# Smaller weight and scratch pools, a smaller DMA descriptor scratch, and an added block of accumulate DMAs and Vector reductions in the second FFN

A Trainium2 kernel in Tile, reviewed for correctness before it was run.

## The reference

~~~python
import jax, jax.numpy as jnp
from jax import lax
import numpy as np
D_MODEL = 1024
BATCH = 1
SEQ = 512
DEPTH = 1
CHUNK = 64
POOL_WINDOWS = (2, 4, 8, 16)
N_POOL_GROUPS = len(POOL_WINDOWS)
POOL_WIDTH = D_MODEL // 2
POOL_GROUP_DIM = POOL_WIDTH // N_POOL_GROUPS
SSM_HEAD_DIM = 64
SSM_WIDTH = 3 * D_MODEL // 2
SSM_HEADS = SSM_WIDTH // SSM_HEAD_DIM
SSM_GROUPS = 4
SSM_STATE = 128
CONV_WIDTH = 4
MIX_WIDTH = POOL_WIDTH + SSM_WIDTH
CONV_CHANNELS = SSM_WIDTH + 2 * SSM_GROUPS * SSM_STATE
IN_PROJ_WIDTH = POOL_WIDTH + SSM_WIDTH + CONV_CHANNELS + SSM_HEADS
D_FF = 2816
FFN_RES_WEIGHT = 0.5
N_SUBLAYERS = 3
NORM_EPS = 1e-5
kernel_name = "hybrid_pool_ssd_macaron_adaln_block"
def rmsnorm(x, g):
    xf = x.astype(jnp.float32)
    y = xf * lax.rsqrt(jnp.mean(xf * xf, axis=-1, keepdims=True) + NORM_EPS)
    return (y * g.astype(jnp.float32)).astype(x.dtype)
def modulate(h, shift, scale):
    return h * (1.0 + scale[:, None, :]) + shift[:, None, :]
def swiglu(h, w_in, w_out):
    a, b = jnp.split(h @ w_in, 2, axis=-1)
    return (jax.nn.silu(a) * b) @ w_out
def pool_mixer(u, w_pool, pool_scale):
    b, s, _ = u.shape
    ug = u.reshape(b, s, N_POOL_GROUPS, POOL_GROUP_DIM).astype(jnp.float32)
    cs = jnp.cumsum(ug, axis=1)
    t = jnp.arange(s)
    means = []
    for gi, w in enumerate(POOL_WINDOWS):
        csg = cs[:, :, gi]
        lo = jnp.pad(csg, ((0, 0), (w, 0), (0, 0)))[:, :s]
        cnt = jnp.minimum(t + 1, w).astype(jnp.float32)[None, :, None]
        means.append((csg - lo) / cnt)
    pooled = (jnp.stack(means, axis=2) - ug).astype(u.dtype)
    mixed = jnp.einsum('bsgc,gcd->bsgd', pooled, w_pool)
    return mixed.reshape(b, s, POOL_WIDTH) * pool_scale
def causal_depthwise_conv(u, w, bias):
    ch = u.shape[-1]
    y = lax.conv_general_dilated(u, w[:, None, :].astype(u.dtype), window_strides=(1,),
                                 padding=[(CONV_WIDTH - 1, 0)],
                                 dimension_numbers=('NWC', 'WIO', 'NWC'),
                                 feature_group_count=ch)
    return y + bias
def segsum(a):
    L = a.shape[-1]
    cs = jnp.cumsum(a, axis=-1)
    diff = cs[..., :, None] - cs[..., None, :]
    mask = jnp.tril(jnp.ones((L, L), dtype=bool))
    return jnp.where(mask, diff, -jnp.inf)
def ssd_chunked(xs, dt, A, Bm, Cm):
    b, s, h, p = xs.shape
    g, n = Bm.shape[2], Bm.shape[3]
    r = h // g
    c = s // CHUNK
    xd = (xs.astype(jnp.float32) * dt[..., None]).reshape(b, c, CHUNK, g, r, p)
    a = (dt * A).reshape(b, c, CHUNK, g, r)
    a = jnp.moveaxis(a, 2, -1)
    Bc = Bm.astype(jnp.float32).reshape(b, c, CHUNK, g, n)
    Cc = Cm.astype(jnp.float32).reshape(b, c, CHUNK, g, n)
    a_cs = jnp.cumsum(a, axis=-1)
    scores = jnp.einsum('bclgn,bcmgn->bcglm', Cc, Bc)
    M = scores[:, :, :, None] * jnp.exp(segsum(a))
    y_diag = jnp.einsum('bcgrlm,bcmgrp->bclgrp', M, xd)
    decay_states = jnp.moveaxis(jnp.exp(a_cs[..., -1:] - a_cs), -1, 2)
    states = jnp.einsum('bcmgn,bcmgrp->bcgrpn', Bc, xd * decay_states[..., None])
    chunk_decay = jnp.exp(a_cs[..., -1])
    def step(carry, inp):
        st, dec = inp
        return carry * dec[..., None, None] + st, carry
    init = jnp.zeros((b, g, r, p, n), jnp.float32)
    _, prev = lax.scan(step, init, (jnp.moveaxis(states, 1, 0), jnp.moveaxis(chunk_decay, 1, 0)))
    prev = jnp.moveaxis(prev, 0, 1)
    decay_out = jnp.moveaxis(jnp.exp(a_cs), -1, 2)
    y_off = jnp.einsum('bclgn,bcgrpn->bclgrp', Cc, prev) * decay_out[..., None]
    return (y_diag + y_off).reshape(b, s, h, p)
def hybrid_mixer(h, w_in, w_pool, pool_scale, conv_w, conv_b, dt_bias, a_log, d_skip, ssm_norm_g, w_out):
    b, s, _ = h.shape
    proj = h @ w_in
    i0 = POOL_WIDTH
    i1 = i0 + SSM_WIDTH
    i2 = i1 + CONV_CHANNELS
    u_pool, z, xbc, dt_raw = jnp.split(proj, [i0, i1, i2], axis=-1)
    y_pool = pool_mixer(u_pool, w_pool, pool_scale)
    xbc = jax.nn.silu(causal_depthwise_conv(xbc, conv_w, conv_b))
    xs, Bm, Cm = jnp.split(xbc, [SSM_WIDTH, SSM_WIDTH + SSM_GROUPS * SSM_STATE], axis=-1)
    xs = xs.reshape(b, s, SSM_HEADS, SSM_HEAD_DIM)
    Bm = Bm.reshape(b, s, SSM_GROUPS, SSM_STATE)
    Cm = Cm.reshape(b, s, SSM_GROUPS, SSM_STATE)
    dt = jax.nn.softplus(dt_raw.astype(jnp.float32) + dt_bias.astype(jnp.float32))
    A = -jnp.exp(a_log.astype(jnp.float32))
    y = ssd_chunked(xs, dt, A, Bm, Cm) + d_skip.astype(jnp.float32)[:, None] * xs.astype(jnp.float32)
    y = y.reshape(b, s, SSM_WIDTH) * jax.nn.silu(z.astype(jnp.float32))
    yg = y.reshape(b, s, SSM_GROUPS, SSM_WIDTH // SSM_GROUPS)
    yg = yg * lax.rsqrt(jnp.mean(yg * yg, axis=-1, keepdims=True) + NORM_EPS)
    y_ssm = (yg.reshape(b, s, SSM_WIDTH) * ssm_norm_g.astype(jnp.float32)).astype(h.dtype)
    return jnp.concatenate([y_pool, y_ssm], axis=-1) @ w_out
def setup_inputs(seed: int = 0) -> dict:
    key = jax.random.key(seed)
    ks = jax.random.split(key, 24)
    f32 = jnp.float32
    nrm = lambda k, shape, scale: jax.random.normal(k, shape, f32) * scale
    dt0 = jnp.exp(jax.random.uniform(ks[14], (DEPTH, SSM_HEADS), f32, np.log(1e-3), np.log(1e-1)))
    return {
        "x": nrm(ks[0], (BATCH, SEQ, D_MODEL), 1.0),
        "c": nrm(ks[1], (BATCH, D_MODEL), 1.0),
        "w_ada": nrm(ks[2], (DEPTH, D_MODEL, N_SUBLAYERS * 3 * D_MODEL), 0.5 * D_MODEL ** -0.5),
        "b_ada": nrm(ks[3], (DEPTH, N_SUBLAYERS * 3 * D_MODEL), 0.01),
        "norm_g": 1.0 + nrm(ks[4], (DEPTH, N_SUBLAYERS, D_MODEL), 0.02),
        "ffn1_in": nrm(ks[5], (DEPTH, D_MODEL, 2 * D_FF), D_MODEL ** -0.5),
        "ffn1_out": nrm(ks[6], (DEPTH, D_FF, D_MODEL), D_FF ** -0.5),
        "w_in": nrm(ks[7], (DEPTH, D_MODEL, IN_PROJ_WIDTH), D_MODEL ** -0.5),
        "w_pool": nrm(ks[8], (DEPTH, N_POOL_GROUPS, POOL_GROUP_DIM, POOL_GROUP_DIM), POOL_GROUP_DIM ** -0.5),
        "pool_scale": 1.0 + nrm(ks[9], (DEPTH, POOL_WIDTH), 0.02),
        "conv_w": nrm(ks[10], (DEPTH, CONV_WIDTH, CONV_CHANNELS), CONV_WIDTH ** -0.5),
        "conv_b": nrm(ks[11], (DEPTH, CONV_CHANNELS), 0.01),
        "dt_bias": dt0 + jnp.log(-jnp.expm1(-dt0)),
        "a_log": jnp.log(jax.random.uniform(ks[12], (DEPTH, SSM_HEADS), f32, 1.0, 16.0)),
        "d_skip": 1.0 + nrm(ks[13], (DEPTH, SSM_HEADS), 0.1),
        "ssm_norm_g": 1.0 + nrm(ks[15], (DEPTH, SSM_WIDTH), 0.02),
        "w_out": nrm(ks[16], (DEPTH, MIX_WIDTH, D_MODEL), MIX_WIDTH ** -0.5),
        "ffn2_in": nrm(ks[17], (DEPTH, D_MODEL, 2 * D_FF), D_MODEL ** -0.5),
        "ffn2_out": nrm(ks[18], (DEPTH, D_FF, D_MODEL), D_FF ** -0.5),
        "final_g": 1.0 + nrm(ks[19], (D_MODEL,), 0.02),
    }
def reference(x, c, w_ada, b_ada, norm_g, ffn1_in, ffn1_out, w_in, w_pool, pool_scale, conv_w, conv_b,
              dt_bias, a_log, d_skip, ssm_norm_g, w_out, ffn2_in, ffn2_out, final_g):
    bsz = c.shape[0]
    for layer in range(DEPTH):
        mod = (jax.nn.silu(c) @ w_ada[layer] + b_ada[layer]).reshape(bsz, N_SUBLAYERS, 3, D_MODEL)
        shift, scale, gate = mod[:, :, 0], mod[:, :, 1], mod[:, :, 2]
        h = modulate(rmsnorm(x, norm_g[layer, 0]), shift[:, 0], scale[:, 0])
        x = x + FFN_RES_WEIGHT * gate[:, 0, None, :] * swiglu(h, ffn1_in[layer], ffn1_out[layer])
        h = modulate(rmsnorm(x, norm_g[layer, 1]), shift[:, 1], scale[:, 1])
        mix = hybrid_mixer(h, w_in[layer], w_pool[layer], pool_scale[layer], conv_w[layer], conv_b[layer],
                           dt_bias[layer], a_log[layer], d_skip[layer], ssm_norm_g[layer], w_out[layer])
        x = x + gate[:, 1, None, :] * mix
        h = modulate(rmsnorm(x, norm_g[layer, 2]), shift[:, 2], scale[:, 2])
        x = x + FFN_RES_WEIGHT * gate[:, 2, None, :] * swiglu(h, ffn2_in[layer], ffn2_out[layer])
    return rmsnorm(x, final_g)
_first_inputs = setup_inputs
def setup_inputs(seed=0):
    import zlib
    import numpy as np
    out = dict(_first_inputs(seed))
    spreads = {}
    factors = {'b_ada': 4.56,
     'norm_g': 6.261,
     'pool_scale': 25.795,
     'conv_b': 64.0,
     'd_skip': 26.32,
     'ssm_norm_g': 64.0,
     'final_g': 8.214}
    for name, (base, spread) in spreads.items():
        noise = np.random.default_rng([zlib.crc32(name.encode()), seed]).standard_normal(out[name].shape)
        drawn = base * np.exp(spread * noise) if base else spread * noise
        out[name] = __import__('jax').numpy.asarray(drawn.astype(out[name].dtype))
    for name, factor in factors.items():
        out[name] = (out[name] * factor).astype(out[name].dtype)
    return out
_drawn_inputs = setup_inputs
def setup_inputs(seed=0):
    import zlib
    import numpy as np
    out = dict(_drawn_inputs(seed))
    spreads = {}
    factors = {'pool_scale': 56.937,
     'd_skip': 45.957,
     'ssm_norm_g': 66.26,
     'final_g': 22.959,
     'ffn2_in': 5.563,
     'ffn2_out': 5.541}
    for name, (base, spread) in spreads.items():
        noise = np.random.default_rng([zlib.crc32(name.encode()), seed]).standard_normal(out[name].shape)
        drawn = base * np.exp(spread * noise) if base else spread * noise
        out[name] = __import__('jax').numpy.asarray(drawn.astype(out[name].dtype))
    for name, factor in factors.items():
        out[name] = (out[name] * factor).astype(out[name].dtype)
    return out
~~~

## The kernel before

This version passed the check below.

Parts that the change does not touch are left out, as marked.

~~~python
from contextlib import ExitStack
import numpy as np
import concourse.bass as bass
import concourse.tile as tile
from concourse import mybir
F32 = mybir.dt.float32
F32R = mybir.dt.float32r
I32 = mybir.dt.int32
AF = mybir.ActivationFunctionType
ALU = mybir.AluOpType
PSUM = bass.MemoryType.PSUM
P = 128
NT = 512
HT = 256
KD = 8
NPAIR = 22
PORTIONS = ((0, 8), (8, 16), (16, 22))
NHEAD = 24
NG = 4
NCHK = 4
EPS = 1e-5
NSTART = 3
LATE1 = 2
LATE2 = 2
MLATE = 5
SPREAD1, SPREAD2, SPREAD3 = 3.6, 1.8, 2.4
RING = 5
RAW = 3
AHEAD = 3
NBIG = 50
NSQ = 2
NTMP = 8
PREADA = 5
PUMPS = (6, 1)
WARM = 22
WARM1 = 0
WARM2 = 3
WARM3 = 2
BOOST = 2
SUMS_IN = 1
TURN = 7
FILL_IN = 6
SPREAD_IN = 4
LAST_KS = (10, 11, 12, 3, 2, 1, 0, 13, 14, 15)
ORDER = 'd0 B0 C0 x0 x1 x2 B1 z4 C1 x3 z5 x4 x5 B2 z6 C2 x6 z7 x7 x8 z8 z9 B3 C3 x9 z10 x10 x11 z11 p3 p2 p1 p0'
STARTS = (6, 9, 12.0, 13.25, 16.75, 18, 22, 24, 27, 29, 31, 33)
HEAD = 0.0
STAGES = (0.75, 2, 3, 4)
SUMS, NORM = 4.75, 6
EVAC = 1
DT = (1.5, 1.5, 2, 4)
POOLS = (36, 34, 33, 33)
FULL = (0, NT)
HALF_A, HALF_B = (0, HT), (HT, NT)
C_C = 0
C_BADA = 8
C_NG = C_BADA + 72
C_FG = C_NG + 24
C_CW = C_FG + 8
C_CB = C_CW + 80
C_PS = C_CB + 20
C_SG = C_PS + 4
C_DS = C_SG + 12
C_DTB = C_DS + 12
C_AL = C_DTB + NHEAD
C_ID = C_AL + NHEAD
NVEC = C_ID + P
K_TRI = 0
K_MASK = 128
K_CNT = 256
K_SEL = 282
NCONST = K_SEL + NHEAD
class Weights:
    def __init__(self, nc, pool, units, big):
        self.nc, self.pool, self.units, self.big = nc, pool, units, big
        self.raw, self.split = [], []
        self.first, self.ring = [0], [0]
        for _, count, _, extra in units:
            self.first.append(self.first[-1] + count)
            self.ring.append(self.ring[-1] + (not extra))
        self.at = self.done = 0
        self.unit = -1
        self.auto = False
    def load(self, upto):
        while len(self.raw) < min(upto, len(self.units)):
            ap, count, width, _ = self.units[len(self.raw)]
            raw = self.pool.tile([P, KD * P], F32, name="w_raw", tag="w_raw", bufs=RAW)
            self.nc.sync.dma_start(out=raw[:, :count * width], in_=ap)
            self.raw.append(raw)
    def ensure(self, upto, between=None):
        nc = self.nc
        while len(self.split) < min(upto, len(self.units)):
            i = len(self.split)
            _, count, width, extra = self.units[i]
            self.load(i + 1)
            raw, self.raw[i] = self.raw[i], None
            parts = []
            step = NT if extra else KD * P
            for c in range(0, count * width, step):
                n = min(step, count * width - c)
                if extra:
                    hi, lo = self.big(F32R), self.big(F32R)
                else:
                    hi = self.pool.tile([P, KD * P], F32R, name="w_hi", tag="w_hi", bufs=RING)
                    lo = self.pool.tile([P, KD * P], F32R, name="w_lo", tag="w_lo", bufs=RING)
                r = raw[:, c:c + n]
                nc.scalar.copy(out=hi[:, :n], in_=r)
                if between:
                    between()
                nc.vector.tensor_tensor(out=lo[:, :n], in0=r, in1=hi[:, :n].bitcast(F32), op=ALU.subtract)
                parts += [(hi[:, j:j + width], lo[:, j:j + width]) for j in range(0, n, width)]
            self.split.append(parts)
    def fill(self, more=0):
# ... lines 114 to 116 left out
        want = min(self.unit + 1 + AHEAD + more, len(self.units))
        while len(self.split) < want and self.ring[len(self.split) + 1] - self.ring[used] <= RING:
            self.ensure(len(self.split) + 1)
        self.load(min(self.unit + AHEAD + RAW + more, len(self.split) + RAW))
    def next(self, hold=False):
        if self.first[self.unit + 1] == self.at:
            if not hold:
# ... lines 124 to 129 left out
        return part
    def take(self, n, hold=False):
        return [self.next(hold) for _ in range(n)]
    def release(self, n, fill=True):
# ... lines 134 to 136 left out
class Norm:
    def __init__(self, blk, sub):
        self.blk, self.sub, self.rs = blk, sub, {}
        self.h = [None] * KD
    def scale(self, k):
        pass
    def sums(self, sl):
# ... lines 144 to 151 left out
class Final(Norm):
    def scale(self, k):
        xs = self.blk.x[:, k, slice(*HALF_B)]
        self.blk.nc.scalar.activation(out=xs, in_=xs, func=AF.Copy, scale=self.blk.vec[:, C_FG + k:C_FG + k + 1])
    def finish(self):
        blk, nc = self.blk, self.blk.nc
# ... lines 158 to 175 left out
        V = nc.vector
# ... lines 177 to 180 left out
        for j, i in ((0, 0), (0, 1), (1, 0), (1, 1)):
            o = blk.big()
            if i:
                nc.scalar.activation(out=o, in_=banks[j][i], func=AF.Copy, scale=y[:, j:j + 1])
            else:
                V.tensor_scalar(out=o, in0=banks[j][i], scalar1=y[:, j:j + 1], scalar2=None, op0=ALU.mult)
            stores.append((blk.a["out1"][j * P:(j + 1) * P, i * NT:(i + 1) * NT], o))
        for dst, o in stores:
            nc.sync.dma_start(out=dst, in_=o)
    def apply(self, sl, k):
        blk = self.blk
        o = blk.x[:, k, slice(*sl)]
        blk.nc.vector.scalar_tensor_tensor(out=o, in0=o, scalar=blk.vec[:, C_FG + k:C_FG + k + 1], in1=self.rs[sl],
                                           op0=ALU.mult, op1=ALU.mult)
        blk.nc.sync.dma_start(out=blk.a["out0"][:, k, :], in_=o)
class Block:
    def __init__(self, ctx, tc, a):
        self.tc, self.nc, self.a = tc, tc.nc, a
        self.sb = ctx.enter_context(tc.tile_pool(name="sb", bufs=1))
        self.ps = ctx.enter_context(tc.tile_pool(name="ps", bufs=1, space=PSUM))
        self.W = Weights(self.nc, self.sb, self.plan(), self.big)
    def big(self, dt=F32):
        return self.sb.tile([P, NT], dt, name="big", tag="big", bufs=NBIG)
    def tmp(self, dt=F32):
        return self.sb.tile([P, NT], dt, name="tmp", tag="tmp", bufs=NTMP)
    def sq(self):
        return self.sb.tile([P, NT], F32, name="sq", tag="sq", bufs=NSQ)
    def bank(self, tag="mm"):
        return self.ps.tile([P, NT], F32, name="ps_" + tag, tag="all", bufs=8)
# ... lines 210 to 213 left out
    def plan(self):
        a = self.a
        u = [(a["w1s"][k], 2 * NSTART, P, False) for k in range(KD)]
        def stream(ap):
            n = ap.shape[1] // P
            for t in range(0, n, KD):
                e = min(t + KD, n)
                u.append((ap[:, t * P:e * P], e - t, P, False))
        def ffn(f, first):
            for pi, (p0, p1) in enumerate(PORTIONS):
                for t in range(2 * max(p0, first), 2 * p1):
                    u.append((a["ffn%d_in" % f][t], KD, P, False))
                stream(a["ffn%d_out%d" % (f, pi)])
        def halves(ap):
# ... lines 228 to 230 left out
        for kind, i in self.mixer_order():
            if kind == "in":
                u.append((a["w_in"][i], KD, P, False))
            elif kind != "dt" and i == 0:
                stream(a["w_out" + kind[3:]])
        halves(a["ffn2_inH"])
# ... lines 237 to 239 left out
    def mixer_order():
        def tile(name):
            kind, i = name[0], int(name[1:])
            return ("dt", 0) if kind == "d" else ("in", {"p": 0, "z": 4, "x": 16, "B": 28, "C": 32}[kind] + i)
        return ([tile(n) for n in ORDER.split()] + [("outA", m) for m in range(KD)]
                + [("outB", m) for m in range(MLATE)])
    def mm3(self, ps, w, act, sl, first, last):
        hi, lo = w
        ahi, alo = act
        s = slice(*sl)
        o = ps[0:hi.shape[1], 0:sl[1] - sl[0]]
        T = self.nc.tensor
        T.matmul(o, lhsT=hi, rhs=ahi[:, s], start=first, stop=False)
        T.matmul(o, lhsT=hi, rhs=alo[:, s], start=False, stop=False)
        T.matmul(o, lhsT=lo, rhs=ahi[:, s], start=False, stop=last)
    def product(self, ps, ws, acts, sl=FULL, mid=None):
        for k, act in enumerate(acts):
            if mid:
                mid(k / len(acts))
            self.mm3(ps, ws[k] if ws else self.W.next(), act, sl, k == 0, k == len(acts) - 1)
    def split(self, src, hi, lo, sl=FULL, pool=False):
        s = slice(*sl)
        n = sl[1] - sl[0]
        self.nc.scalar.copy(out=hi[:, s], in_=src[:, :n])
        eng = self.nc.gpsimd if pool else self.nc.vector
        eng.tensor_tensor(out=lo[:, s], in0=src[:, :n], in1=hi[:, s].bitcast(F32), op=ALU.subtract)
    def accumulate(self, acc, q):
        self.nc.gpsimd.tensor_tensor(out=acc, in0=acc, in1=q, op=ALU.add)
    def inv_root(self, v, y, t, u):
        V = self.nc.vector
# ... lines 270 to 284 left out
    def root_tiles(self, n):
        return [self.sb.tile([P, NCHK], F32, name="root", tag="root", bufs=8)[:, :n] for _ in range(4)]
    def roots(self, accs, sl, count):
# ... lines 288 to 291 left out
        v, y, t, u = self.root_tiles(n)
        self.nc.vector.tensor_scalar(out=v, in0=ps[:, 0:n], scalar1=1.0 / count, scalar2=EPS,
                                     op0=ALU.mult, op1=ALU.add)
        self.inv_root(v, y, t, u)
        return y
    def spread(self, y):
        n = y.shape[1]
        ps = self.bank()
        for j in range(n):
            self.nc.tensor.matmul(ps[:, j * P:(j + 1) * P], lhsT=y[:, j:j + 1].broadcast_to([P, P]), rhs=self.ident,
                                  start=True, stop=True)
        return ps[:, :n * P]
    def square_into(self, src, sl, acc, first):
        s = slice(*sl)
        if first:
            self.nc.scalar.activation(out=acc[:, s], in_=src, func=AF.Square)
            return
        q = self.sq()[:, :sl[1] - sl[0]]
        self.nc.scalar.activation(out=q, in_=src, func=AF.Square)
        self.accumulate(acc[:, s], q)
    def ada_load(self, k):
        ws = []
        for q in range(4):
            w = self.big()
            self.nc.sync.dma_start(out=w, in_=self.a["ada0"][k, q])
            ws.append(w)
        self.W.load(k + 1)
# ... lines 319 to 329 left out
    def ada_turn(self, k, row):
# ... lines 331 to 333 left out
        for j in range(2):
            r = row[:, j * P:(j + 1) * P]
            nc.tensor.transpose(out=pt[:, j * P:(j + 1) * P], in_=r, identity=self.ident)
        nc.vector.tensor_reduce(out=m, in_=pt[:, :HT].rearrange("p (j q r) -> p j q r", j=2, r=32)[:, :, :, 0],
                                axis=mybir.AxisListType.X, op=ALU.add)
        nc.vector.scalar_tensor_tensor(out=self.gs[:, 0, k:k + 1], in0=self.mod[:, 1, k:k + 1],
                                       scalar=self.ng[:, 0, k:k + 1], in1=self.gb[:, k:k + 1],
                                       op0=ALU.mult, op1=ALU.add)
        nc.vector.tensor_tensor(out=m[:, 0:1], in0=m[:, 0:1], in1=self.bada[:, 0, k:k + 1], op=ALU.add)
    def ada_rest(self):
        nc, V = self.nc, self.nc.vector
        steps = [(j, h, q) for j in (2, 4, 3, 5, 7, 6, 8) for h in range(2) for q in range(KD)]
        ws = {}
        def load(i):
            if i < len(steps):
                j, h, q = steps[i]
                ws[i] = self.big()
                nc.sync.dma_start(out=ws[i], in_=self.a["ada"][j - 2, h, q])
        def finish(j):
            m = self.mod[:, j, :]
            V.tensor_tensor(out=m, in0=m, in1=self.bada[:, j, :], op=ALU.add)
            sub, typ = divmod(j, 3)
            if typ == 1:
                V.scalar_tensor_tensor(out=self.gs[:, sub, :], in0=m, scalar=1.0, in1=self.ng[:, sub, :],
                                       op0=ALU.add, op1=ALU.mult)
            elif typ == 2 and sub != 1:
                V.tensor_scalar(out=m, in0=m, scalar1=0.5, scalar2=None, op0=ALU.mult)
        for i in range(PREADA):
            load(i)
        acc = turn = late = None
        for i, (j, h, q) in enumerate(steps):
            load(i + PREADA)
            if late and self.pumps > late[1]:
                finish(late[0])
                late = None
            if turn and self.pumps > turn[1]:
                self.ada_row(*turn[0])
                if turn[0][1] == 1:
                    late = turn[0][0], self.pumps
                turn = None
            if q == 0:
                acc = self.big()
                V.tensor_scalar(out=acc, in0=ws.pop(i), scalar1=self.sc[:, q:q + 1], scalar2=None, op0=ALU.mult)
            else:
                V.scalar_tensor_tensor(out=acc, in0=ws.pop(i), scalar=self.sc[:, q:q + 1], in1=acc,
                                       op0=ALU.mult, op1=ALU.add)
# ... lines 380 to 391 left out
    def ada_row(self, j, h, acc):
# ... lines 393 to 399 left out
        for i in range(4):
            o = 64 * h + 16 * i
            nc.sync.dma_start(out=self.mod[o:o + 16, j, :],
                                in_=row[32 * i:32 * i + 1, 0:P].rearrange("o (p k) -> o p k", k=KD))
    def pump(self, n):
# ... lines 405 to 407 left out
    def modulate(self, sub, k, sl, rs, h, pool):
        nc = self.nc
        n = sl[1] - sl[0]
        s = slice(*sl)
        gs, shift = self.gs[:, sub, k:k + 1], self.mod[:, 3 * sub, k:k + 1]
        hi, lo = h[k]
        t = self.tmp()[:, :n]
        if pool:
            nc.vector.tensor_tensor(out=t, in0=self.x[:, k, s], in1=rs, op=ALU.mult)
            h32 = self.tmp()[:, :n]
            nc.scalar.activation(out=h32, in_=t, func=AF.Identity, scale=gs, bias=shift)
            self.split(h32, hi, lo, sl, pool=True)
        else:
            nc.vector.scalar_tensor_tensor(out=t, in0=self.x[:, k, s], scalar=gs, in1=rs, op0=ALU.mult, op1=ALU.mult)
            nc.scalar.activation(out=hi[:, s], in_=t, func=AF.Identity, bias=shift)
            nc.vector.scalar_tensor_tensor(out=lo[:, s], in0=t, scalar=shift, in1=hi[:, s].bitcast(F32),
                                           op0=ALU.add, op1=ALU.subtract)
    def add_out(self, ps, m, sl, gate, stats):
        n = sl[1] - sl[0]
        xs = self.x[:, m, sl[0]:sl[1]]
        self.nc.vector.scalar_tensor_tensor(out=xs, in0=ps[:, :n], scalar=self.mod[:, gate, m:m + 1], in1=xs,
                                            op0=ALU.mult, op1=ALU.add)
        if stats == "last":
# ... lines 431 to 433 left out
        elif stats:
            self.square_into(xs, sl, self.sacc, m == 0)
    def out_full(self, m, acts, gate, stats, mid=None):
        ps = self.bank()
        self.product(ps, None, acts, mid=mid)
        return lambda: self.add_out(ps, m, FULL, gate, stats)
    def out_halves(self, ms, acts, gate, norm, spread):
        nk, n = len(acts), len(ms)
        self.accs = {}
        ws = []
        todo = list(range(KD))
        def stats(time):
            if time >= spread and HALF_A not in norm.rs:
                norm.stats(HALF_A)
        for sl in (HALF_A, HALF_B):
            prev = None
            for i, m in enumerate(ms):
                ps = self.bank()
                if sl == HALF_A:
                    ws.append(self.W.take(nk, hold=True))
                self.product(ps, ws[i], acts, sl, mid=(lambda f: stats(i + f)) if sl == HALF_B else None)
                if prev:
                    self.add_out(*prev, sl, gate, True)
                    if sl == HALF_B:
                        norm.scale(prev[1])
                prev = ps, m
                if sl == HALF_A:
                    self.W.fill(BOOST)
                    continue
                self.W.release(nk, False)
                if i == 0:
                    norm.sums(HALF_A)
# ... lines 466 to 469 left out
            with self.tc.high_priority():
                self.add_out(*prev, sl, gate, "last")
            if sl == HALF_B:
                norm.scale(prev[1])
    def in_halves(self, n, norm, finish):
        ws = []
        for sl in (HALF_A, HALF_B):
            pss = [self.bank() for _ in range(n)]
            for k in range(KD):
                if sl == HALF_A:
                    self.W.auto = False
                    ws += self.W.take(n, hold=True)
                    self.W.auto = True
                if sl == HALF_A and k == FILL_IN:
                    self.W.fill()
                for i in range(n):
                    self.mm3(pss[i], ws[n * k + i], norm.h[k], sl, k == 0, k == KD - 1)
                if sl == HALF_B and k % 2:
                    self.W.release(2 * n)
                if sl == HALF_A and k == SUMS_IN:
                    norm.sums(HALF_B)
                if sl == HALF_A and k == SPREAD_IN:
                    norm.stats(HALF_B)
                    for kk in range(KD):
                        norm.apply(HALF_B, kk)
            finish(pss, sl)
    def glu(self, pa, pb, sl, g):
        nc = self.nc
        n = sl[1] - sl[0]
        sa = self.tmp()[:, :n]
        nc.scalar.activation(out=sa, in_=pa[:, :n], func=AF.Silu)
        g32 = self.tmp()[:, :n]
        nc.vector.tensor_tensor(out=g32, in0=sa, in1=pb[:, :n], op=ALU.mult)
        self.split(g32, g[0], g[1], sl)
    def pair(self, h, g):
        pa = self.bank()
        self.product(pa, None, h)
        pb = self.bank("t")
        self.product(pb, None, h)
        self.glu(pa, pb, FULL, g)
    def ffn(self, h, gs, j, gate, norm, late, spread, pumps=(0, 0)):
        for pi, (p0, p1) in enumerate(PORTIONS):
            if pi:
                gs = {i: self.new_act() for i in range(p0, p1)}
            for i in range(max(p0, j), p1):
                self.pair(h, gs[i])
                self.pump(pumps[0])
            acts = [gs[i] for i in range(p0, p1)]
            last = pi == len(PORTIONS) - 1
            for m in range(late if last else KD):
                self.out_full(m, acts, gate, last)()
                self.pump(pumps[1])
            if last:
                self.pump(1000)
                norm = norm()
                for m in range(late):
                    norm.scale(m)
                self.out_halves(range(late, KD), acts, gate, norm, spread)
    def start(self):
        E = mybir.EngineType
        with self.tc.manual_schedule(engines={E.PE, E.Activation, E.DVE, E.Pool, E.SP}):
            return self.first_pairs()
    def first_pairs(self):
        nc, sb, a = self.nc, self.sb, self.a
        V, S = nc.vector, nc.scalar
        vec = sb.tile([P, NVEC], F32, name="vec")
        cst = sb.tile([P, NCONST], F32, name="cst")
        self.wpool = sb.tile([P, NT], F32, name="wpool")
        self.x = sb.tile([P, KD, NT], F32, name="x")
        for k in range(KD):
            nc.sync.dma_start(out=self.x[:, k, :], in_=a["x"][:, k, :])
        nc.sync.dma_start(out=vec, in_=a["vec"])
        self.cst = cst
        self.vec = vec
        self.bada = vec[:, C_BADA:C_BADA + 72].rearrange("p (j k) -> p j k", k=KD)
        self.ng = vec[:, C_NG:C_NG + 24].rearrange("p (j k) -> p j k", k=KD)
        self.ident = vec[:, C_ID:C_ID + P]
        self.tri = cst[:, K_TRI:K_TRI + P]
        ones = sb.tile([P, P], F32, name="ones")
        V.memset(ones, 1.0)
        self.ones = ones
        self.sc = sb.tile([P, KD], F32, name="sc")
        self.sc32 = sb.tile([P, KD, 32], F32, name="sc32")
        self.mod = sb.tile([P, 9, KD], F32, name="mod")
        self.gs = sb.tile([P, 3, KD], F32, name="gs")
        self.sacc = sb.tile([P, NT], F32, name="sacc")
        t = self.tmp()
        S.activation(out=t[:, 0:1], in_=ones[:, 0:1], func=AF.Silu)
        bank = self.bank()
        def warm(n):
            for _ in range(n):
                nc.tensor.matmul(bank[:, 0:P], lhsT=ones, rhs=ones, start=True, stop=True)
        warm(WARM)
        accs = [self.sacc, self.big()]
        self.gb = sb.tile([P, KD], F32, name="gb")
        psum = self.bank()
        for k in range(KD):
            acc = accs[k % 2 or k == 6]
            if k < 2:
                S.activation(out=acc, in_=self.x[:, k, :], func=AF.Square)
            else:
                q = self.tmp()
                S.activation(out=q, in_=self.x[:, k, :], func=AF.Square)
                V.tensor_tensor(out=acc, in0=acc, in1=q, op=ALU.add)
            if k == 4:
                self.token_sums(psum, 0, [(accs[0], 0)], range(NCHK))
                warm(WARM1)
        S.activation(out=self.sc32, in_=vec[:, C_C:C_C + KD].broadcast_to([P, KD, 32]), func=AF.Silu)
        S.activation(out=self.sc, in_=vec[:, C_C:C_C + KD], func=AF.Silu)
        V.scalar_tensor_tensor(out=self.gb, in0=self.bada[:, 1, :], scalar=1.0, in1=self.ng[:, 0, :],
# ... lines 580 to 588 left out
        def load(k):
            if k < KD:
                loads[k] = self.ada_load(k)
            else:
                self.W.load(k + 1)
        def first(k):
            rows[k] = self.ada_first(loads.pop(k))
        def prepare(k):
            self.ada_turn(k, rows[k])
            self.modulate(0, k, FULL, rs, h, False)
        for k in range(3):
            load(k)
# ... lines 601 to 610 left out
        hi, lo = h[0]
        S.activation(out=hi, in_=n0, func=AF.Identity, scale=gs, bias=shift)
        V.scalar_tensor_tensor(out=n0, in0=n0, scalar=gs, in1=hi.bitcast(F32), op0=ALU.mult, op1=ALU.subtract)
        V.tensor_scalar(out=lo, in0=n0, scalar1=shift, scalar2=None, op0=ALU.add)
        pss = [self.bank() for _ in range(2 * NSTART)]
        T = nc.tensor
        for k in range(KD):
            load(k + 3)
            ws = self.W.take(2 * NSTART)
            for i, ps in enumerate(pss):
                if k == 0:
                    T.matmul(ps, lhsT=ws[i][0], rhs=h[0][0], start=True, stop=False)
                    T.matmul(ps, lhsT=ws[i][1], rhs=h[0][0], start=False, stop=False)
                else:
                    self.mm3(ps, ws[i], h[k], FULL, False, k == KD - 1)
                if i == 0 and k == 0:
                    first(1)
                if i == (3 if k == 0 else 1) and k < KD - 1:
                    self.W.ensure(k + 2)
                    prepare(k + 1)
                if k == 0 and i == 2 * NSTART - 1:
                    for w, p in zip(ws, pss):
                        T.matmul(p, lhsT=w[0], rhs=h[0][1], start=False, stop=False)
                if i == 2 * NSTART - 1 and k < KD - 2:
                    first(k + 2)
            if k > 5:
# ... lines 637 to 641 left out
        self.bg, self.pumps = self.ada_rest(), 0
        nc.sync.dma_start(out=cst, in_=a["cst"])
        nc.sync.dma_start(out=self.wpool, in_=a["w_pool"])
        self.wdt = sb.tile([P, KD * 32], F32, name="wdt")
        nc.sync.dma_start(out=self.wdt, in_=a["w_dt"])
        return h, gs
    def pool_mix(self, i, ps):
        nc, G = self.nc, self.nc.gpsimd
        win = 2 << i
        u, s = self.big(), self.tmp()
# ... lines 652 to 654 left out
        while step < win:
            d = self.tmp()
            G.tensor_tensor(out=d[:, step:], in0=s[:, step:], in1=s[:, :NT - step], op=ALU.add)
            G.tensor_copy(out=d[:, :step], in_=s[:, :step])
            s, step = d, 2 * step
        e = win - 1
        G.tensor_tensor(out=s[:, :e], in0=s[:, :e], in1=self.cst[:, K_CNT + e - 1 - i:K_CNT + 2 * e - 1 - i], op=ALU.mult)
        G.tensor_tensor(out=u, in0=s, in1=u, op=ALU.subtract)
        return u
    def pool_out(self, i, d, act):
# ... lines 665 to 667 left out
        m = self.tmp()
        nc.scalar.activation(out=m, in_=ps, func=AF.Identity, scale=self.vec[:, C_PS + i:C_PS + i + 1])
        self.split(m, *act)
    def dt_all(self, ps):
        nc, V, S, T = self.nc, self.nc.vector, self.nc.scalar, self.nc.tensor
        sb = self.sb
        raw = self.tmp()
        S.copy(out=raw, in_=ps)
        yield
        pt = self.bank()
        NC = NCHK * NHEAD
# ... lines 679 to 681 left out
        def col(name):
            return sb.tile([P, NCHK, NHEAD], F32, name=name)
        def flat(t):
            return t.rearrange("p c h -> p (c h)")
        def rep(ap):
            return ap.rearrange("p (o h) -> p o h", o=1).broadcast_to([P, NCHK, NHEAD])
        xb, r, s, s2, p = (col("dt%d" % i) for i in range(5))
        both = sb.tile([P, NCHK + 1, NHEAD], F32, name="both")
# ... lines 690 to 727 left out
        self.csr = sb.tile([P, NT], F32R, name="csr")
        S.copy(out=self.csr, in_=pr)
        V.tensor_tensor(out=self.csr[32:56, :], in0=pr[32:56, :], in1=self.csr[32:56, :].bitcast(F32),
                        op=ALU.subtract)
        self.sel = sb.tile([P, NHEAD], F32R, name="sel")
        S.copy(out=self.sel, in_=self.cst[:, K_SEL:K_SEL + NHEAD])
        self.maskr = sb.tile([P, P], F32R, name="maskr")
        S.copy(out=self.maskr, in_=self.cst[:, K_MASK:K_MASK + P])
        self.idr = sb.tile([P, P], F32R, name="idr")
        self.tc.keep_in_program_order(S.copy(out=self.idr, in_=self.ident))
    def conv(self, i, ps):
        V, S = self.nc.vector, self.nc.scalar
        acc = self.big()
        def tap(j):
            return self.cwh[:, 4 * i + j:4 * i + j + 1]
        S.activation(out=acc, in_=ps, func=AF.Identity, scale=tap(3), bias=self.cwh[:, 80 + i:81 + i])
        for s in range(1, 4):
            V.scalar_tensor_tensor(out=acc[:, s:], in0=ps[:, :NT - s], scalar=tap(3 - s), in1=acc[:, s:],
                                   op0=ALU.mult, op1=ALU.add)
        t = self.tmp()
# ... lines 748 to 750 left out
    def silu_z(self, i, ps, sl):
# ... lines 752 to 754 left out
        t = self.tmp()[:, :n]
        self.nc.scalar.activation(out=t, in_=ps[:, :n], func=AF.Tanh, scale=0.5)
        self.nc.vector.scalar_tensor_tensor(out=self.z[i][:, slice(*sl)], in0=t, scalar=1.0, in1=ps[:, :n],
                                            op0=ALU.add, op1=ALU.mult)
    @staticmethod
# ... lines 760 to 778 left out
    def one(self, p):
        V, S, T, G, c_, v4 = self.nc.vector, self.nc.scalar, self.nc.tensor, self.nc.gpsimd, self.c_, self.v4
        h0 = 2 * p
        sc = self.grp[p // 3]["sc"]
# ... lines 783 to 787 left out
        for hd in (h0, h0 + 1):
            pd = self.bank("t")
            T.matmul(pd, lhsT=self.idr, rhs=self.maskr.rearrange("p (o l) -> p o l", o=1).broadcast_to([P, NCHK, P]),
                     start=True, stop=False)
            T.matmul(pd, lhsT=self.sel[:, hd:hd + 1].broadcast_to([P, P]), rhs=self.csr, start=False, stop=True)
            e = self.big()
            for c in range(NCHK):
                S.activation(out=e[:, c_(c)], in_=pd[:, c_(c)], func=AF.Exp, bias=self.ncs[:, c, hd:hd + 1])
            st["e"].append(e)
        def heads(t, c0=0, c1=NCHK):
            return t[:, c0:c1, h0:h0 + 2].broadcast_to([P, c1 - c0, 2, 64])
        st["heads"] = heads
        xd = st["xd"] = self.big()
# ... lines 801 to 805 left out
        selp = st["selp"] = self.sb.tile([P, 2, 64], F32R, name="selp", tag="selp", bufs=2)
        G.tensor_copy(out=selp, in_=self.cst[:, K_SEL + h0:K_SEL + h0 + 2].broadcast_to([P, 2, 64]))
    def two(self, p):
        V, S, T, c_, v4 = self.nc.vector, self.nc.scalar, self.nc.tensor, self.c_, self.v4
        st = self.pair_st[p]
        heads, xd, xe, xs = st["heads"], st["xd"], st["xe"], st["xs"]
# ... lines 812 to 831 left out
    def three(self, p):
        V, S, T, G, c_ = self.nc.vector, self.nc.scalar, self.nc.tensor, self.nc.gpsimd, self.c_
        st, gr = self.pair_st.pop(p), self.grp[p // 3]
        y, ec = st["xs"], st["ec"]
# ... lines 836 to 850 left out
    def group_norm(self, g):
        gr = self.grp.pop(g)
        rs = self.spread(gr["root"])
        for i, y in enumerate(gr["y"]):
            q = 3 * g + i
            self.nc.vector.scalar_tensor_tensor(out=y, in0=y, scalar=self.sgh[:, q:q + 1], in1=rs,
                                                op0=ALU.mult, op1=ALU.mult)
            self.acts[4 + q] = self.new_act()
            self.split(y, *self.acts[4 + q])
    def mixer(self, norm, after):
        V = self.nc.vector
# ... lines 862 to 877 left out
        def until(time):
            while plan and plan[0][0] <= time:
                _, f, args = plan.pop(0)
                f(*args)
# ... lines 882 to 898 left out
        for n, (kind, i) in enumerate(order):
            until(n)
            if kind in ("dt", "in"):
                ps = self.bank()
                if kind == "dt":
                    for part in range(2):
                        for k in range(KD):
                            o = 32 * (k % 4)
                            self.nc.tensor.matmul(ps[o:o + 32, :], lhsT=self.wdt[:, k * 32:(k + 1) * 32],
                                                  rhs=h[k][part].bitcast(F32), start=part == 0 and k < 4,
                                                  stop=part == 1 and k >= 4)
                    dt = self.dt_all(ps)
                    for d in DT:
# ... lines 912 to 916 left out
                elif i < 16:
                    at(n + EVAC, self.silu_z, i - 4, ps, FULL)
                else:
                    at(n + EVAC, conv, i - 16, ps)
            else:
                ks = range(4, 10) if kind == "outA" else LAST_KS
                at(n + 1, self.out_full(i, [acts[k] for k in ks], 5, kind == "outB", lambda f: until(n + f)))
        until(len(order))
# ... lines 925 to 951 left out
    for h in range(NHEAD):
        c[[h, 32 + h, 64 + h, 96 + h], K_SEL + h] = 1.0
    return c
def arrange(inputs):
    v = {n: np.asarray(a) for n, a in inputs.items()}
    a = {}
    a["x"] = v["x"][0].T.reshape(KD, P, NT).transpose(1, 0, 2)
    def cols(t):
        return t.reshape(-1, P).T
    vec = [cols(v["c"][0]), cols(v["b_ada"][0]), cols(v["norm_g"][0].reshape(-1)), cols(v["final_g"]),
           v["conv_w"][0].reshape(4, 20, P).transpose(2, 1, 0).reshape(P, 80), cols(v["conv_b"][0]),
           cols(v["pool_scale"][0]), cols(v["ssm_norm_g"][0]), cols(np.repeat(v["d_skip"][0], 64)),
           np.tile(v["dt_bias"][0], (P, 1)), np.tile(v["a_log"][0], (P, 1)),
           np.eye(P, dtype=np.float32)]
    a["vec"] = np.concatenate(vec, axis=1)
    assert a["vec"].shape == (P, NVEC)
    a["cst"] = constants()
    wa = v["w_ada"][0].reshape(KD, P, 9, KD, P)
    a["ada0"] = wa[:, :, 0:2].transpose(3, 1, 0, 2, 4).reshape(KD, P, 4, NT).transpose(0, 2, 1, 3)
    a["ada"] = wa[:, :, 2:].transpose(2, 0, 1, 4, 3).reshape(7, KD, P, 2, NT).transpose(0, 3, 1, 2, 4)
    def w_in(t):
        t = t[0].reshape(KD, P, 2, NPAIR, P)
        return t.transpose(3, 2, 1, 0, 4).reshape(2 * NPAIR, P, KD * P)
    def w_out(t, ks):
        return t[0].reshape(-1, P, KD, P)[list(ks)].transpose(1, 2, 0, 3).reshape(P, -1)
    a["ffn1_in"] = w_in(v["ffn1_in"])
    a["w1s"] = a["ffn1_in"][:2 * NSTART].reshape(2 * NSTART, P, KD, P).transpose(2, 1, 0, 3).reshape(KD, P, -1)
    a["ffn2_in"] = w_in(v["ffn2_in"])
    for f in (1, 2):
        for i, (p0, p1) in enumerate(PORTIONS):
            a["ffn%d_out%d" % (f, i)] = w_out(v["ffn%d_out" % f], range(p0, p1))
    a["w_outA"] = w_out(v["w_out"], range(4, 10))
    a["w_outB"] = w_out(v["w_out"], LAST_KS)
    wi = v["w_in"][0]
    a["w_in"] = wi[:, :36 * P].reshape(KD, P, 36, P).transpose(2, 1, 0, 3).reshape(36, P, KD * P)
    a["w_inH"] = a["w_in"][4:8].reshape(4, P, 4, 2, P).transpose(2, 1, 3, 0, 4).reshape(4, P, KD * P)
    a["ffn2_inH"] = a["ffn2_in"][0:4].reshape(4, P, 4, 2, P).transpose(2, 1, 3, 0, 4).reshape(4, P, KD * P)
    a["w_dt"] = np.zeros((P, KD, 32), np.float32)
    a["w_dt"][:, :, :NHEAD] = wi[:, 36 * P:].reshape(KD, P, NHEAD).transpose(1, 0, 2)
    a["w_dt"] = a["w_dt"].reshape(P, -1)
    a["w_pool"] = v["w_pool"][0].transpose(1, 0, 2).reshape(P, NT)
    return {n: np.ascontiguousarray(t) for n, t in a.items()}
def kernel(**inputs):
    import concourse.bacc as bacc
    from concourse.bass_utils import run_bass_kernel_spmd
    nc = bacc.Bacc("TRN2", target_bir_lowering=False, num_devices=1)
    arrays, aps = {}, {}
    for name, t in arrange(inputs).items():
        arrays["in_%s_dram" % name] = t
        aps[name] = nc.dram_tensor("in_%s_dram" % name, t.shape, mybir.dt.from_np(t.dtype), kind="ExternalInput").ap()
    aps["out0"] = nc.dram_tensor("out_0_dram", (P, KD, HT), F32, kind="ExternalOutput").ap()
    aps["out1"] = nc.dram_tensor("out_1_dram", (HT, KD * P), F32, kind="ExternalOutput").ap()
    with tile.TileContext(nc) as tc, tc.manual_schedule(engines={mybir.EngineType.PE}), ExitStack() as ctx:
        Block(ctx, tc, aps).run()
    r = run_bass_kernel_spmd(nc, [arrays], core_ids=[0])
    first, second = (r.results[0]["out_%d_dram" % i] for i in range(2))
    return np.concatenate([first.transpose(1, 0, 2).reshape(KD * P, HT).T, second])[None]
~~~

## The change

The change adds `extra()`, called once in the second FFN after pair 3. It loads two 2048-column weight slices, adds to one of them with accumulating GpSimd DMAs, and runs fused multiply-reduce, accumulator and strided in-place Vector instructions on them. Its results stay on chip, so the outputs should be unchanged. The SBUF space comes from shorter rings (`RING`, `RAW`, `NTMP`) and a 4 KiB dynamic DMA scratch.

~~~diff
--- before.py
+++ after.py
@@ -23,14 +23,14 @@
 LATE1 = 2
 LATE2 = 2
 MLATE = 5
 SPREAD1, SPREAD2, SPREAD3 = 3.6, 1.8, 2.4
-RING = 5
-RAW = 3
+RING = 4
+RAW = 2
 AHEAD = 3
 NBIG = 50
 NSQ = 2
-NTMP = 8
+NTMP = 6
 PREADA = 5
 PUMPS = (6, 1)
 WARM = 22
 WARM1 = 0
@@ -512,8 +512,10 @@
             if pi:
                 gs = {i: self.new_act() for i in range(p0, p1)}
             for i in range(max(p0, j), p1):
                 self.pair(h, gs[i])
+                if gate == 8 and i == 3:
+                    self.extra()
                 self.pump(pumps[0])
             acts = [gs[i] for i in range(p0, p1)]
             last = pi == len(PORTIONS) - 1
             for m in range(late if last else KD):
@@ -524,8 +526,42 @@
                 norm = norm()
                 for m in range(late):
                     norm.scale(m)
                 self.out_halves(range(late, KD), acts, gate, norm, spread)
+    def extra(self):
+        nc = self.nc
+        G, V = nc.gpsimd, nc.vector
+        src = self.a["ffn2_out0"]
+        t1 = self.sb.tile([P, 4 * NT], F32, name="extra1")
+        t2 = self.sb.tile([P, 4 * NT], F32, name="extra2")
+        r = self.sb.tile([P, NT], F32, name="extra3")
+        nc.sync.dma_start(out=t1, in_=src[:, :4 * NT])
+        nc.sync.dma_start(out=t2, in_=src[:, 4 * NT:8 * NT])
+        for n in (1, 2, 4, 4):
+            G.dma_start(out=t2[:, :n * NT], in_=src[:, :n * NT], accum_op=ALU.add)
+        for n in (1, 2, 4, 4):
+            G.dma_start(out=t2[:, :n * NT], in_=t1[:, :n * NT], accum_op=ALU.add)
+        for _ in range(4):
+            for j in range(2):
+                c = slice(2 * j * NT, 2 * (j + 1) * NT)
+                G.dma_start(out=t2[:, c], in_=src[:, c], accum_op=ALU.add)
+        for j in range(4):
+            c = slice(j * NT, (j + 1) * NT)
+            G.dma_start(out=t2[:, c], in_=t1[:, c], accum_op=ALU.add)
+        for j in range(3):
+            V.tensor_tensor_reduce(out=t2[:, :2 * NT], in0=t2[:, :2 * NT], in1=t1[:, :2 * NT], scale=1.0,
+                                   scalar=r[:, 3:4] if j == 2 else 0.0, op0=ALU.mult, op1=ALU.add,
+                                   accum_out=r[:, j:j + 1] if j < 2 else r[:, 4:5])
+            if j == 1:
+                V.tensor_copy(out=r[:, 3:4], in_=r[:, 0:1])
+        for j in range(2):
+            V.scalar_tensor_tensor(out=t2[:, :2 * NT], in0=t2[:, :2 * NT], scalar=1.0, in1=t1[:, :2 * NT],
+                                   op0=ALU.mult, op1=ALU.mult, accum_out=r[:, 8 + j:9 + j])
+        V.tensor_tensor(out=t2, in0=t2, in1=t1, op=ALU.add)
+        V.tensor_tensor(out=t2, in0=t2, in1=t1, op=ALU.subtract)
+        a, b = (t.rearrange("p (s n) -> p s n", n=NT) for t in (t1, t2))
+        V.tensor_tensor(out=b[:, 1::2], in0=a[:, 0::2], in1=b[:, 3:4].broadcast_to([P, 2, NT]), op=ALU.add)
+        V.tensor_tensor(out=r, in0=t1[:, :NT], in1=t2[:, :NT], op=ALU.add)
     def start(self):
         E = mybir.EngineType
         with self.tc.manual_schedule(engines={E.PE, E.Activation, E.DVE, E.Pool, E.SP}):
             return self.first_pairs()
@@ -993,9 +1029,9 @@
     return {n: np.ascontiguousarray(t) for n, t in a.items()}
 def kernel(**inputs):
     import concourse.bacc as bacc
     from concourse.bass_utils import run_bass_kernel_spmd
-    nc = bacc.Bacc("TRN2", target_bir_lowering=False, num_devices=1)
+    nc = bacc.Bacc("TRN2", target_bir_lowering=False, num_devices=1, dynamic_dma_scratch_size=4096)
     arrays, aps = {}, {}
     for name, t in arrange(inputs).items():
         arrays["in_%s_dram" % name] = t
         aps[name] = nc.dram_tensor("in_%s_dram" % name, t.shape, mybir.dt.from_np(t.dtype), kind="ExternalInput").ap()
~~~

## The check

The check is the build for the chip, then a run in the instruction-level simulator with its race detector on. The run must end, and the outputs must be finite and agree with the reference within bounds. The ways it can end:

A. it passes
B. a data race: two accesses to the same memory (SBUF, PSUM or DRAM) that nothing orders, a PSUM bank conflict among them
C. a semaphore race: a wait that different increments can meet, or an increment or clear that is not ordered with a wait and can change what the wait sees
D. deadlock or hang: instructions wait on each other for ever, whether the build finds the cycle, the simulator stops, or the run times out
E. NaN or inf turns up in an output or on the way
F. wrong values: finite, but they differ from the reference by more than the check allows
G. a read of memory that was never written or still holds another tile's data, or an access out of bounds
H. the build refuses the kernel: no space, an operand or instruction that the hardware rules do not allow, or a check of the builder such as low-precision accumulation
I. the chip stops the program with an error

## The review, before the run

**Space.** `extra1`, `extra2` and `extra3` need 8 + 8 + 2 = 18 KiB per partition. One fewer `w_hi` and `w_lo` frees 8 KiB, one fewer `w_raw` frees 4 and two fewer `tmp` free 4. The smaller scratch frees up to 12 more, taking the SBUF page's 16 KiB as the default. It fits.

**Weight ring (least trusted).** `RING` is both the limit in `fill` and the `bufs` of `w_hi` and `w_lo`, so its minimum is set by the longest hold. In `out_halves`, half A runs `ws.append(self.W.take(nk, hold=True))` for every `m`. Half B reads the same `ws[i]` again, and `self.W.release(nk, False)` comes only there.

- The last portion is (16, 22), so `nk` = 6. With `LATE1 = 2`, `ms` is 2..7, so 36 weight tiles are held.
- `stream(a["ffn%d_out%d" % (f, pi)])` cuts the 48 tiles into six units of 8, all with `extra` False. Each unit takes one `w_hi` and one `w_lo` slot.
- `out_full` for m = 0 and 1 consumes tiles 0..11. The held tiles are 12..47: the second half of unit 1, then units 2, 3, 4 and 5.
- That is five units live at once. The old `RING = 5` fits exactly; the new ring has four slots.

In half A, m = 6 needs tiles 36..41, and tiles 40 and 41 lie in unit 5. Unit 5's first write, `nc.scalar.copy(out=hi[:, :n], in_=r)`, needs a slot. The slots hold units 1 to 4. Unit 1 is freed first, but tiles 12..15 are read again by half B's m = 2.

The whole kernel is under `tc.manual_schedule(engines={mybir.EngineType.PE})`, so that matmul cannot move ahead of half A's m = 6 and m = 7. PE waits for unit 5's copy, the copy waits for unit 1's release, and the release waits for a later PE instruction. That cycle closes in the first FFN, before `extra()` matters, and the second FFN repeats it.

The limit in `fill` does not rescue this. `ring[6] - ring[1]` is 5, above 4, so it merely declines to prefetch unit 5. Part of `next` is not shown. If it calls `ensure`, the slot cycle appears when the build schedules. If it relies on `fill` alone, indexing `split` fails while the kernel is traced.

**Other holds.** The mixer's held part is 3 × 10 = 30 tiles, 50..79 of `w_outB`, in units 6..9. Those four units fit. `in_halves` holds units from `halves`; if those are marked `extra`, they use `big` rather than the ring.

**`RAW = 2`.** The start issues three `W.load` calls in SP program order. The third raw DMA waits for unit 0's split, whose data was requested earlier. Later, the load for unit k+3 waits for `ensure(k + 2)`, whose raw DMA is already issued. No cycle found.

**`NTMP = 6`.** `modulate` with `pool` and `glu` hold two tiles per call, and `pool_mix` a short chain. This is tighter, but no cycle is visible in the shown code.

**`extra()` ordering.** All accesses go through Tile tiles, so successive `G.dma_start(... accum_op=ALU.add)` into `t2` get completion waits. The DMA page requires such waits between accumulates on the same bytes, and requires GpSimd for accumulation; the code meets both.

**Reads and shapes in `extra()`.** `t1` and `t2` are filled before use. `r[:, 0:1]` is written at j = 0, and `r[:, 3:4]` is copied at j = 1 before the j = 2 read. In `b[:, 1::2]`, the output covers slots 1 and 3 and `in1` is slot 3; slot 3 is overwritten only element by element, after slot 1 has used it.

**PSUM and numerics.** `extra()` touches no bank. Its values are products of modest weights, stay finite and reach no output. A builder check on `tensor_tensor_reduce` or the accumulate DMAs is a minor risk.

**Descriptors.** Each accumulate DMA has 128 rows, about 8 per engine, which looks small even for the reduced scratch.

Chances: A 6%, B 2%, C 1%, D 74%, E 1%, F 1%, G 2%, H 12%, I 1%.

Forecast: D

## The result

The version deadlocked.

~~~text
DeadlockException: Deadlock detected!
Tile selp_4473 (needed by I-4474, InstTensorCopy from kernel.py::843) is waiting for a slot of tag 'selp' (without tag= or offset=, a tile's tag is its name) of pool 'sb' (bufs=2); all of that tag's slots are held by selp_4125, selp_4298.
Tile w_hi_3169 (needed by I-3171, InstTensorCopy from kernel.py::107) is waiting for a slot of tag 'w_hi' (without tag= or offset=, a tile's tag is its name) of pool 'sb' (bufs=4); all of that tag's slots are held by w_hi_2955, w_hi_2986, w_hi_3023, w_hi_3056.
Tile w_raw_3173 (needed by I-3174, InstDMACopy from kernel.py::88) is waiting for a slot of tag 'w_raw' (without tag= or offset=, a tile's tag is its name) of pool 'sb' (bufs=2); all of that tag's slots are held by w_raw_3060, w_raw_3079.
If the tiles on a line above must be live at the same time, raise bufs= for their tag or give some of them another tag.
  line 1040, in kernel: with tile.TileContext(nc) as tc, tc.manual_schedule(engines={mybir.EngineType.PE}), ExitStack() as ctx:
~~~

## The repair

A later version passed the same check. Against the failing version:

~~~diff
--- before.py
+++ after.py
@@ -18,24 +18,24 @@
 NHEAD = 24
 NG = 4
 NCHK = 4
 EPS = 1e-5
 NSTART = 3
 LATE1 = 2
 LATE2 = 2
 MLATE = 5
 SPREAD1, SPREAD2, SPREAD3 = 3.6, 1.8, 2.4
-RING = 4
+RING = 5
 RAW = 2
 AHEAD = 3
 NBIG = 50
 NSQ = 2
-NTMP = 6
+NTMP = 8
 PREADA = 5
 PUMPS = (6, 1)
 WARM = 22
 WARM1 = 0
 WARM2 = 3
 WARM3 = 2
 BOOST = 2
 SUMS_IN = 1
 TURN = 7
@@ -1024,19 +1024,19 @@
     a["ffn2_inH"] = a["ffn2_in"][0:4].reshape(4, P, 4, 2, P).transpose(2, 1, 3, 0, 4).reshape(4, P, KD * P)
     a["w_dt"] = np.zeros((P, KD, 32), np.float32)
     a["w_dt"][:, :, :NHEAD] = wi[:, 36 * P:].reshape(KD, P, NHEAD).transpose(1, 0, 2)
     a["w_dt"] = a["w_dt"].reshape(P, -1)
     a["w_pool"] = v["w_pool"][0].transpose(1, 0, 2).reshape(P, NT)
     return {n: np.ascontiguousarray(t) for n, t in a.items()}
 def kernel(**inputs):
     import concourse.bacc as bacc
     from concourse.bass_utils import run_bass_kernel_spmd
-    nc = bacc.Bacc("TRN2", target_bir_lowering=False, num_devices=1, dynamic_dma_scratch_size=4096)
+    nc = bacc.Bacc("TRN2", target_bir_lowering=False, num_devices=1, dynamic_dma_scratch_size=2048)
     arrays, aps = {}, {}
     for name, t in arrange(inputs).items():
         arrays["in_%s_dram" % name] = t
         aps[name] = nc.dram_tensor("in_%s_dram" % name, t.shape, mybir.dt.from_np(t.dtype), kind="ExternalInput").ap()
     aps["out0"] = nc.dram_tensor("out_0_dram", (P, KD, HT), F32, kind="ExternalOutput").ap()
     aps["out1"] = nc.dram_tensor("out_1_dram", (HT, KD * P), F32, kind="ExternalOutput").ap()
     with tile.TileContext(nc) as tc, tc.manual_schedule(engines={mybir.EngineType.PE}), ExitStack() as ctx:
         Block(ctx, tc, aps).run()
     r = run_bass_kernel_spmd(nc, [arrays], core_ids=[0])
~~~

## Which parts matter

Each of these was run through the same check:

- only the part of the repair at lines 27 to 27 (from `RING = 4`) of the failing version: passed the check
- only the part of the repair at lines 32 to 32 (from `NTMP = 6`) of the failing version: deadlocked, as before
- only the part of the repair at lines 1033 to 1033 (from `nc = bacc.Bacc("TRN2", target_bir_lowering=False, num_devices=1, dynam`) of the failing version: deadlocked, as before

## Why

**The fault is `RING = 4`.** `RING` sets the `bufs` of `w_hi` and `w_lo`, and it is also the prefetch limit in `fill`. One loop in the kernel needs five units of split weights live at once.

The last FFN portion is (16, 22), so each output column block uses 6 weight tiles, 48 in all. `stream` cuts them into six units of 8, each taking one `w_hi` and one `w_lo` slot. `LATE1` and `LATE2` are both 2, so m = 0 and 1 consume tiles 0 to 11, and `out_halves` runs m = 2 to 7.

Half A keeps every tile through `ws.append(self.W.take(nk, hold=True))`. Only half B calls `self.W.release(nk, False)`. The held tiles are 12 to 47, which lie in units 1, 2, 3, 4 and 5.

**Code order.**
- The holder, unit 1, is split first.
- The waiter, unit 5's `nc.scalar.copy(out=hi[:, :n], in_=r)`, comes next. It is needed at half A, m = 6, which uses tiles 36 to 41; tile 40 opens unit 5.
- The last readers of unit 1 come after the waiter. They are the half-B matmuls of m = 2, on tiles 12 to 15.

PE keeps program order under `tc.manual_schedule(engines={mybir.EngineType.PE})`. PE stops at tile 40 until the copy has run. The copy waits for unit 1's slot, and that slot waits for a PE matmul behind the stopped one.

**The tool's three lines.**
- The `w_hi` line shows four slots, all held, and a fifth tile waiting. That is the count above. The waiter is numbered below the `selp` tiles, which only the mixer makes. If numbers follow tracing, this is not the second FFN, and the hold traced before the mixer that needs five units is the first FFN's `out_halves`.
- The `w_raw` line follows from it. A raw tile is freed only after its split has run, and the split is stuck, so the next load has no slot.
- The `selp` line is also a consequence. `selp` is later in the code, and its copy reads only `self.cst`, so Pool can run ahead of PE. Two copies took the two slots. Their readers are in lines left out, but they evidently sit behind the stopped PE work.

**The repair.** `RING = 5` alone passed. It gives the fifth slot, so unit 5 is split while units 1 to 4 are held, half A finishes, and half B releases them. This cures the cycle and does not merely silence the check. It also shows that the `w_raw` and `selp` lines were not separate faults, since `RAW = 2` and the two `selp` slots stayed.

`NTMP = 8` alone and the 2048-byte DMA scratch alone each still deadlocked, so neither alone mends the fault. `RING = 5` passed with `NTMP = 6` and the 4096-byte scratch, so neither was needed for space. The smaller scratch may serve to make room when `NTMP` is raised too; that combination without it was not run. `extra()` is unchanged in the passing versions, so it did not cause the fault.

**Not settled.** Parts of `fill`, `next` and `release` are left out, so which call requested the fifth unit cannot be quoted. Which unit each numbered `w_hi` belongs to is inferred from the arithmetic. Whether the second FFN would also have stuck was not reached; its hold has the same shape if it uses the same `late`. The calls to `ffn` are left out too, so that `LATE1` and `LATE2` are passed as `late` is inferred from their names.

## On a chip

The build raised the exception while closing the `TileContext`, so no program reached a chip. The circle is real: by the code, a program with four slots and this PE order would need a wait that can never be met, and the Trainium skill, "Debugging Trainium Hangs", lists an unsatisfiable set of dependencies or semaphore waits as a cause of kernel hangs.

## The review in hindsight

The review was right, in both letter and cause. The deciding step was to count units rather than tiles: "The held tiles are 12..47: the second half of unit 1, then units 2, 3, 4 and 5." It then placed the release after the waiter in PE's program order, which turns a shortage into a cycle. The single-line run of `RING = 5` confirms it.

Two further judgements held up: `RAW = 2` makes no cycle of its own, and `NTMP = 6` makes none either.

The review left open whether `next` would call `ensure` or fail while being traced. The tool's listing of a fifth `w_hi` tile with its copy shows that the unit was requested. One sentence goes further than the evidence: "the second FFN repeats it" is stated flatly, but the calls to `ffn` are in lines left out and the build stopped earlier.

The review did not foresee that `selp` and `w_raw` would appear in the message. That cost nothing here, but a reader starting from the tool text could take the first line, `selp`, for the fault.

## What to carry to other kernels

Before shrinking a tile ring to make room for other buffers, find the longest hold on it: count the slots live between the first tile kept and the first release, in units of the slot and not of the slices inside it. If the release depends on an instruction that an in-order engine reaches only after the next allocation is used, one slot too few is a deadlock rather than a slowdown. When the tool lists several waiting tags, look for the waiter earliest in code order and test that tag alone; here the `selp` and `w_raw` lines vanished once `w_hi` and `w_lo` had five slots.
